# A change to a kernel

A Trainium2 kernel in raw Bass. Each change is traced through the code before it is run; then its result is given, and at the end why.

## The inputs

From the reference program:

~~~python
D_MODEL = 1024
BATCH = 1
SEQ = 512
DEPTH = 2
N_GROUPS = 4
GROUP_WIDTH = D_MODEL // N_GROUPS
D_MIX = N_GROUPS * GROUP_WIDTH
HEAD_DIM = 64
N_HEADS_G = GROUP_WIDTH // HEAD_DIM
RWKV_LORA = 32
RWKV_DECAY_SCALE = math.exp(-0.5)
RWKV_LNX_EPS = 64e-5
RWKV_IN = 3 * GROUP_WIDTH + 2 * RWKV_LORA
RWKV_COLS = RWKV_IN + GROUP_WIDTH
BRANCH_COLS = 4 * GROUP_WIDTH
W_IN_COLS = RWKV_COLS + 3 * BRANCH_COLS
CONV_WIDTH = 3
MOBA_BLOCK = 256
MOBA_TOPK = 3
MOBA_QBLOCK = 128
RET_CHUNK = 128
REL_BUCKETS = 32
REL_MAX_DIST = 128
NORM_EPS = 1e-6
kernel_name = "hymba_style_rwkv7_conv_moba_retnet_hybrid"
_drawn_inputs = setup_inputs
def setup_inputs(seed: int = 0) -> dict:
    key = jax.random.key(seed)
    ks = jax.random.split(key, 17)
    f32 = jnp.float32
    nrm = lambda k, shape: jax.random.normal(k, shape, f32)
    G, L = GROUP_WIDTH, RWKV_LORA
    return {
        "x": nrm(ks[0], (BATCH, SEQ, D_MODEL)),
        "norm_w": 1.0 + 0.02 * nrm(ks[1], (DEPTH, D_MODEL)),
        "w_in": nrm(ks[2], (DEPTH, D_MODEL, W_IN_COLS)) * D_MODEL ** -0.5,
        "w_out": nrm(ks[3], (DEPTH, D_MIX, D_MODEL)) * D_MIX ** -0.5,
        "rwkv_mu": jax.random.uniform(ks[4], (DEPTH, RWKV_IN), f32),
        "rwkv_w0": 0.5 * nrm(ks[5], (DEPTH, G)),
        "rwkv_w2": nrm(ks[6], (DEPTH, L, G)) * 0.5 * L ** -0.5,
        "rwkv_a0": 0.5 * nrm(ks[7], (DEPTH, G)),
        "rwkv_a2": nrm(ks[8], (DEPTH, L, G)) * 0.5 * L ** -0.5,
        "rwkv_k_k": 0.85 + 0.05 * nrm(ks[9], (DEPTH, G)),
        "rwkv_k_a": 1.0 + 0.05 * nrm(ks[10], (DEPTH, G)),
        "rwkv_r_k": 0.1 * nrm(ks[11], (DEPTH, N_HEADS_G, HEAD_DIM)),
        "rwkv_lnx_w": 1.0 + 0.02 * nrm(ks[12], (DEPTH, G)),
        "rwkv_lnx_b": 0.02 * nrm(ks[13], (DEPTH, G)),
        "conv_w": nrm(ks[14], (DEPTH, CONV_WIDTH, G)) * CONV_WIDTH ** -0.5,
        "rel_bias": 0.5 * nrm(ks[15], (REL_BUCKETS, N_HEADS_G)),
        "final_norm_w": 1.0 + 0.02 * nrm(ks[16], (D_MODEL,)),
    }
def setup_inputs(seed=0):
    import zlib
    import numpy as np
    out = dict(_drawn_inputs(seed))
    spreads = {}
    factors = {'rwkv_k_k': 8.0,
     'rwkv_lnx_w': 6.953,
     'rwkv_lnx_b': 6.882,
     'final_norm_w': 8.165,
     'rel_bias': 3.522}
    for name, (base, spread) in spreads.items():
        noise = np.random.default_rng([zlib.crc32(name.encode()), seed]).standard_normal(out[name].shape)
        drawn = base * np.exp(spread * noise) if base else spread * noise
        out[name] = __import__('jax').numpy.asarray(drawn.astype(out[name].dtype))
    for name, factor in factors.items():
        out[name] = (out[name] * factor).astype(out[name].dtype)
    return out
~~~

## The kernel

This version passes the check below. Parts that the changes do not touch are left out, as marked.

~~~python
import math
from contextlib import ExitStack
import numpy as np
import concourse.bass as bass
from concourse import mybir
F32 = mybir.dt.float32
F32R = mybir.dt.float32r
I32 = mybir.dt.int32
U8 = mybir.dt.uint8
ALU = mybir.AluOpType
ACT = mybir.ActivationFunctionType
AX_X = mybir.AxisListType.X
P = 128
DEPTH = 2
T = 512
# ... lines 16 to 53 left out
MU, W0, A0, KKP, KAP, RKP, LNW, LNB, CONVW, NORMW = 0, 7, 9, 11, 13, 15, 17, 19, 21, 27
N_ROWS, N_PAR = 27, 35
# ... lines 56 to 66 left out
PARTS = ((0, 1), (2,), (3,))
# ... lines 68 to 74 left out
    out, at = [], 0
# ... lines 76 to 81 left out
def layer_steps():
    s = [("norm",), ("k_pair",)]
    s += [("shift", "k0"), ("shift", "k1"), ("kk_input",), ("shift", "wa"), ("shift", "r0"), ("kk_square",),
          ("kk_norm",), ("lora_tanh",), ("shift", "r1"), ("lora",), ("shift", "v0"), ("decay_scan",), ("shift", "v1"),
          ("decay_exp",), ("factors", 0), ("gate", "rwkv", 0), ("factors", 1), ("gate", "rwkv", 1), ("factors", 2)]
    s += [("copy", "rq0"), ("copy", "rq1"), ("bonus",), ("rotate", "rq0"), ("scores", 0),
          ("copy", "rk0"), ("rotate", "rq1"), ("scores", 1), ("copy", "rk1"), ("rotate", "rk0"), ("to_rows", "v"), ("scores", 2),
          ("copy", "rv0"), ("rotate", "rk1"), ("scores", 3), ("copy", "rv1"), ("to_rows", "kap"), ("to_rows", "bet"), ("block_rows", 0),
          ("gate", "ret", 0), ("to_rows", "rv"), ("to_rows", "alp"), ("block_rows", 1), ("gate", "ret", 1), ("to_rows", "rk"),
# ... lines 91 to 93 left out
    slots = 2 * len(last)
    mid, after = [[] for _ in range(slots)], [[] for _ in range(slots)]
# ... lines 96 to 101 stand in the diff
                    (20, ("chunk_y",)), (21, ("ln_mean",)), (21, ("ln_square",)), (22, ("ln_var",))]:
        mid[i].append(step)
    for c in range(1, NCH - 1):
        mid[12 + c].insert(0, ("chain", c))
    after[9] += [("ret_root",), ("ret_recip", 0)]
    for u in range(UNITS + 1):
        if u > 0:
            mid[11 + 2 * u].append(("attend_turn", u - 1))
            after[11 + 2 * u].append(("attend_values", u - 1))
            if u % 3 == 0:
                after[11 + 2 * u].append(("attend_out", u // 3 - 1))
        if u < UNITS:
            after[11 + 2 * u].append(("attend_scores", u))
            mid[12 + 2 * u].append(("attend_norm", u))
    for i, step in [(10, ("ret_recip", 1)), (11, ("ret_recip", 2)), (12, ("ret_recip", 3)), (13, ("ret_finish", 0)), (14, ("ret_finish", 1)),
                    (21, ("conv_taps", 0)), (24, ("conv_taps", 1)), (22, ("ln_recip", 0)), (23, ("ln_recip", 1)), (25, ("ln_recip", 2)), (26, ("ln_recip", 3)),
                    (26, ("ln_scale", 0)), (27, ("ln_scale", 1)), (28, ("rwkv_finish", 0)), (29, ("rwkv_finish", 1)), (30, ("conv_out", 0))]:
        after[i].append(step)
    for i in range(slots):
        step, job = last[i // 2], project_name(last[i // 2])
        s += [("quarter", job, 2 * (i % 2))] + mid[i] + [("quarter", job, 2 * (i % 2) + 1)]
        if i < slots - 1:
            s += [step] * (i % 2) + after[i]
# ... lines 125 to 139 left out
    layer = []
# ... lines 141 to 228 left out
def trunk_kernel(nc, x, norm_w, w_in, w_out, rwkv_mu, rwkv_w0, rwkv_w2, rwkv_a0, rwkv_a2, rwkv_k_k,
# ... lines 230 to 234 left out
    for part, names in (("pro", pro), ("layer", per_layer), ("epi", epi)):
# ... lines 236 to 245 left out
    def locate(name, layer):
        part = "pro" if layer < 0 else "epi" if layer >= DEPTH else "layer"
        bank, nf, nr, readers = place[part, name]
        if part != "pro":
# ... lines 250 to 252 left out
    with ExitStack() as ctx:
        def sb(name, shape, dt=F32):
            return ctx.enter_context(nc.sbuf_tensor(name, shape, dt))
        bank = [ctx.enter_context(nc.psum_tensor(f"bank{i}", [P, 512], F32)) for i in range(8)]
        XY = sb("x_or_y", [P, KT, T])
        act_hi = sb("act_hi", [P, KT, T], F32R)
        act_lo = sb("act_lo", [P, KT, T], F32R)
        w_raw = sb("w_raw", [P, RAW, KT, P])
        w_hi = sb("w_hi", [P, HI, KT, P], F32R)
        w_lo = sb("w_lo", [P, LO, KT, P], F32R)
        PG = 1040
        pages = sb("pages", [P, 25 * PG])
        cst = sb("constants", [P, N_CONST])
        lmask = sb("level_mask", [P, 2, len(LEVELS), CH], U8)
        bias = sb("bias", [P, HEADS, T])
        par = sb("params", [P, DEPTH, N_PAR])
        der = sb("params_derived", [P, DEPTH, N_DER])
# ... lines 270 to 275 stand in the diff
            return page(i).rearrange("p (a t) -> p a t", a=2)
        def half(i, j):
            return pages[:, i * PG + 512 * j:i * PG + 512 * (j + 1)]
# ... lines 279 to 281 left out
        ident, head_mean, all_mean = const("ident"), const("head_mean"), const("all_mean")
        R, K, V, TH, TA, KN, PI = (pair(i) for i in (0, 1, 2, 3, 4, 5, 7))
        Pd = pages[:, 6 * PG:7 * PG].rearrange("p (a c t) -> p a c t", a=2, c=NCH)
        AR = pages[:, 8 * PG:8 * PG + 2048].rearrange("p (x a t) -> p x a t", x=2, a=2)
        WA = page(10)[:, 0:T]
# ... lines 287 to 310 left out
        Y1 = pair(24)
# ... lines 312 to 314 left out
        LNS, RY, RSQ = pair(11), pair(8), pair(24)
        sem = {}
        def s(name):
            if name not in sem:
                sem[name] = ctx.enter_context(nc.semaphore(name))
            return sem[name]
        bank_full = [s(f"bank{i}_full") for i in range(8)]
        bank_read = [s(f"bank{i}_read") for i in range(8)]
        SIGNALS = {
            "h_raw": KT, "h_hi": KT, "h_split": KT,
            "kk_sq": 2, "kk_unit": 2, "lora_in": 1, "decay_sum": 2,
# ... lines 326 to 332 stand in the diff
        def full(job, layer):
            b, nf, _, _ = locate(job, layer)
            return bank_full[b], nf + 1
        def read(job, layer, n=None):
            b, _, nr, readers = locate(job, layer)
            return bank_read[b], nr + (readers if n is None else n)
        def ps(job, layer):
            return bank[locate(job, layer)[0]]
# ... lines 341 to 346 left out
        def _(sp):
# ... lines 348 to 350 left out
            load(cst[:, a0:a1], consts[:, a0:a1], "const_a")
# ... lines 352 to 421 left out
            for layer in range(DEPTH):
                while i < (layer + 1) * n_stream:
# ... lines 424 to 442 left out
                    if j == TILES.index("mq0"):
                        sp.wait_ge(*full("rows_v1", layer))
                        for p in range(2):
                            sp.wait_ge(*read(f"bonus{p}", layer))
# ... lines 447 to 461 left out
        def _(pool):
# ... lines 463 to 465 left out
            pool.wait_ge(s("const_a"), 16)
# ... lines 467 to 486 left out
        def _(pe):
            mm = pe.matmul
            def begin(job, layer):
                b, nf, nr, _ = locate(job, layer)
                if nr > 0:
                    pe.wait_ge(bank_read[b], nr)
                return bank[b]
            def end(ins, job, layer):
                ins.then_inc(bank_full[locate(job, layer)[0]], 1)
            pe.wait_ge(s("const_a"), 16)
# ... lines 497 to 524 left out
            for layer in range(DEPTH):
# ... lines 526 to 556 left out
                def norm():
                    pe.wait_ge(s("rms"), layer + 1)
                    b = begin("rn", layer)
                    for t in range(NT):
                        ins = mm(b[:, t * P:(t + 1) * P], rms[:, t:t + 1].to_broadcast([P, P]), ident, start=True, stop=True)
                    end(ins, "rn", layer)
                    if layer == 0:
                        pe.wait_ge(s("par_loaded"), 16 * 10)
                        for l in range(DEPTH):
                            b = begin(f"params{l}", -1)
                            end(pe.transpose(b[:, 0:N_ROWS], par_rows[:, l, :], ident[0:N_ROWS, 0:N_ROWS]), f"params{l}", -1)
# ... lines 568 to 572 left out
                def shift(job):
# ... lines 574 to 580 left out
                    project(f"cc{p}")
                def conv_h(p):
# ... lines 583 to 595 stand in the diff
                        for z, r0 in (("zw", 0), ("za", LORA)):
                            b = begin(f"{z}{p}", layer)
# ... lines 598 to 606 stand in the diff
                        if what in ("mv", "rv"):
                            pe.wait_ge(*read(f"{what}{p}", layer))
                        elif what == "rk":
                            pe.wait_ge(*at("rotated", layer, 3 + p))
                        elif what == "v":
                            pe.wait_ge(*read(f"v{p}", layer))
                        else:
                            pe.wait_ge(*at({"kap": "kappa", "bet": "beta", "alp": "alpha"}[what], layer))
                        b = begin(f"rows_{what}{p}", layer)
                        for t in range(NT):
                            ins = pe.transpose(b[:, t * P:(t + 1) * P], src[:, p, t * P:(t + 1) * P], ident)
                        end(ins, f"rows_{what}{p}", layer)
                def scores(t):
                    if t == 0:
                        pe.wait_ge(*at("rho", layer))
                    for p in range(2):
                        for hh in range(2):
                            job = f"scores{t}{p}{hh}"
                            b = begin(job, layer)
# ... lines 626 to 687 left out
                def attend_values(u):
                    p, part = divmod(u, len(PARTS))
# ... lines 690 to 798 left out
                def retain_scores(p):
                    banks = [begin(f"rs{2 * p + hh}", layer) for hh in range(2)]
                    for c in range(NT):
                        ts = slice(c * P, (c + 1) * P)
                        for hh in range(2):
                            hr = slice(64 * hh, 64 * hh + 64)
                            ins = mm(banks[hh][:, ts], RK[hr, p, ts], RQ[hr, p, ts], start=True, stop=True)
                            if c == NT - 1:
                                end(ins, f"rs{2 * p + hh}", layer)
                def retain_values(p):
# ... lines 809 to 812 left out
                    yb = begin(f"ret_y{p}", layer)
                    for c in range(NT):
                        ts = slice(c * P, (c + 1) * P)
                        for hh in range(2):
                            h, hr = 2 * p + hh, slice(64 * hh, 64 * hh + 64)
                            mm(yb[hr, ts], rows["rv"][:, c, h * N:(h + 1) * N], RSB[:, hh, ts], start=c == 0, stop=False, skip_group_check=True)
                    for c in range(1, NT):
                        ts = slice(c * P, (c + 1) * P)
                        for hh in range(2):
                            hr = slice(64 * hh, 64 * hh + 64)
                            ins = mm(yb[hr, ts], RST[hr, p, c - 1, :], RQ[hr, p, ts], start=False, stop=c == NT - 1, skip_group_check=True)
                    end(ins, f"ret_y{p}", layer)
                def ln_mean():
                    for p in range(2):
                        pe.wait_ge(*read(f"y2{p}", layer))
                        b = begin(f"mean{p}", layer)
# ... lines 829 to 842 stand in the diff
                            product("out0", n)
                            product("out1", n)
                    elif m > 1:
# ... lines 846 to 851 left out
                run = dict(norm=norm, k_pair=k_pair, quarter=quarter, shift=shift, copy=copy, gate=gate, conv_c=conv_c, conv_h=conv_h,
                           conv_b=conv_b, kk_square=kk_square, lora=lora, bonus=bonus, to_rows=to_rows, scores=scores,
# ... lines 854 to 857 left out
                for name, *args in STEPS:
                    if name in run:
                        run[name](*args)
        @block.scalar
        def _(act):
            go = act.activation
            act.wait_ge(s("const_a"), 16)
            go(small[:, 24:25], const("eps")[:, 0:1], ACT.Sqrt)
# ... lines 866 to 868 left out
            for t in range(NT):
                act.wait_ge(s(f"x_loaded{t}"), 16)
                go(page(12), page(17 + t), ACT.Square, scale=D ** -0.5, accum_out=mean_sq[:, t:t + 1]).then_inc(s("x_mean"), 1)
                act.wait_ge(s("x_mean"), t + 1)
            go(root, mean_sq, ACT.Sqrt, bias=const("eps")[:, 0:1]).then_inc(s("root"), 1)
            for m in range(1, KT, 2):
                act.wait_ge(*full(f"x_in{m}", -1))
                go(XY[:, m, :], ps(f"x_in{m}", -1)[:, :], ACT.Copy).then_inc(done(f"x_in{m}", -1), 1)
            def weight_high(job, layer):
# ... lines 878 to 882 left out
                for a in range(2):
                    k = slice(a * KT // 2, (a + 1) * KT // 2)
                    go(w_hi[:, i % HI, k, :], w_raw[:, i % RAW, k, :], ACT.Copy).then_inc(s("w_high"), 1)
            def square_x(layer, m):
# ... lines 887 to 889 left out
                go(half(24, m % 2) if m > 0 else half(11, 0), XY[:, m, :], ACT.Square).then_inc(s("x_sq"), 1)
            for layer in range(DEPTH + 1):
                if layer > 0:
                    act.wait_ge(*full("stat", layer - 1))
                    go(root, ps("stat", layer - 1)[:, 0:NT], ACT.Sqrt, bias=const("eps")[:, 0:1]).then_inc(done("stat", layer - 1), 1)
                if layer == DEPTH:
# ... lines 896 to 898 left out
                    go(page(17 + t), page(17 + t), ACT.Copy, scale=rms[:, t:t + 1]).then_inc(s(f"scaled{t}"), 1)
                    break
                def norm():
                    for k in range(KT):
                        act.wait_ge(*at("h_raw", layer, k + 1))
                        go(act_hi[:, k, :], half(13 + k // 2, k % 2), ACT.Copy).then_inc(s("h_hi"), 1)
                def shift(job):
                    act.wait_ge(*full(job, layer))
                    dst = {"k": K, "r": R, "v": V}[job[0]][:, int(job[1]), :] if job != "wa" else WA
                    n = 64 if job == "wa" else P
                    c = MUC + MU_ROW[job]
                    if job == "k0":
                        if layer == 0:
                            for l in range(DEPTH):
                                act.wait_ge(*full(f"params{l}", -1))
                                go(par[:, l, 0:N_ROWS], ps(f"params{l}", -1)[:, 0:N_ROWS], ACT.Copy).then_inc(done(f"params{l}", -1), 1)
                        act.wait_ge(s("derived"), 5)
                    go(dst[0:n], ps(job, layer)[0:n, :], ACT.Identity, scale=der[0:n, layer, c:c + 1]).then_inc(done(job, layer), 1)
                    weight_high(job, layer)
# ... lines 918 to 923 stand in the diff
                        act.wait_ge(*full(f"kk{p}", layer))
                        go(KN[:, p, :], ps(f"kk{p}", layer)[:, :], ACT.Sqrt, scale=64.0).then_inc(done(f"kk{p}", layer), 1)
                def lora_tanh():
                    act.wait_ge(*read("wa", layer))
                    go(WA[0:LORA], WA[0:LORA], ACT.Tanh).then_inc(s("lora_in"), 1)
                def lora():
                    for p in range(2):
                        for z, dst, c in (("zw", TH, HW0), ("za", TA, HA0)):
                            act.wait_ge(*full(f"{z}{p}", layer))
                            go(dst[:, p, :], ps(f"{z}{p}", layer)[:, :], ACT.Tanh, scale=0.5, bias=der[:, layer, c + p:c + p + 1])\
                                .then_inc(done(f"{z}{p}", layer), 1)
                def decay_exp():
                    for p in range(2):
                        act.wait_ge(*at("decay_sum", layer, p + 1))
# ... lines 938 to 943 stand in the diff
                    act.wait_ge(*full(job, layer))
                    act.wait_ge(s("x_spill"), 16 * KT * (layer + 1))
                    go(XY[:, k, :], ps(job, layer)[:, :], ACT.Tanh, scale=0.5).then_inc(done(job, layer), 1)
                    weight_high(job, layer)
                def copy(job):
# ... lines 949 to 961 left out
                    go(dst, ps(job, layer)[:, :], ACT.Copy).then_inc(done(job, layer), 1)
                    weight_high(job, layer)
                def to_rows(what):
                    for p in range(2) if what != "rv" else ():
                        job = f"rows_{what}{p}"
# ... lines 967 to 973 left out
                        else:
                            if what == "mv":
                                act.wait_ge(*read(f"ret_ms{1}", layer))
                            go(rows[what][:, :, p * P:(p + 1) * P], src.rearrange("p (t c) -> p t c", t=NT), ACT.Copy).then_inc(done(job, layer), 1)
# ... lines 978 to 984 left out
                def attend_scores(u):
                    e = unit_first(u)
                    for hh in range(2):
                        for j, (qb, c0, w) in enumerate(unit_blocks(u)):
# ... lines 989 to 991 left out
                            go(pb, pb, ACT.Exp, bias=row_max[:, n:n + 1], accum_out=row_sum[:, n:n + 1]).then_inc(s("prob"), 1)
                def attend_turn(u):
                    w = sum(w for _, _, w in unit_blocks(u))
                    for hh in range(2):
                        act.wait_ge(*full(f"pt{u}_{hh}", layer))
                        go(PT[:, hh, 0:w], ps(f"pt{u}_{hh}", layer)[:, 0:w], ACT.Copy).then_inc(done(f"pt{u}_{hh}", layer), 1)
                def conv_b(p):
                    weight_high(f"cb{p}", layer)
                def conv_h(p):
                    weight_high(f"ch{p}", layer)
                    act.wait_ge(*read(f"ch{p}", layer))
                    act.wait_ge(*at("conv_pad", layer))
                    go(CA[:, p, :], CU[:, p, 0:T], ACT.Copy, scale=par[:, layer, CONVW + p:CONVW + p + 1]).then_inc(s("conv_tap"), 1)
                def conv_c(p):
# ... lines 1006 to 1008 left out
                    go(CU[:, p, 2:T + 2], ps(f"cc{p}", layer)[:, :], ACT.Copy).then_inc(done(f"cc{p}", layer), 1)
                    weight_high(f"cc{p}", layer)
                def chunk_b():
                    blocks = BA.rearrange("p (g o h) x i -> p o g h x i", o=2, h=HEADS)
                    for odd in range(2):
                        act.wait_ge(*full(f"b{odd}", layer))
                        go(blocks[:, odd, :, :, 0, :], ps(f"b{odd}", layer)[:, :].rearrange("p (g h c) -> p g h c", g=2, h=HEADS), ACT.Copy)\
                            .then_inc(done(f"b{odd}", layer), 1)
                def chunk_uw():
                    for t in range(NT):
                        act.wait_ge(*full(f"uw{t}", layer))
                        go(UW[:, t * HEADS:(t + 1) * HEADS, :, :],
                           ps(f"uw{t}", layer)[:, :].rearrange("p (m x i) -> p m x i", m=HEADS, x=2), ACT.Copy)\
                            .then_inc(done(f"uw{t}", layer), 1)
                def chunk_y1():
                    act.wait_ge(*at("y_ret", layer))
                    for c in range(2):
                        act.wait_ge(*full(f"y1{c}", layer))
                        for p in range(2):
                            ins = go(Y1[:, p, :].rearrange("p (t c i) -> p t c i", c=2, i=CH)[:, :, c, :],
                                     ps(f"y1{c}", layer)[:, p * 256:(p + 1) * 256].rearrange("p (t i) -> p t i", i=CH), ACT.Copy)
                        ins.then_inc(done(f"y1{c}", layer), 1)
                def retain_state():
                    if layer == 0:
                        act.wait_ge(s("const_b"), 16 * 4)
                    act.wait_ge(*full("ret_state", layer))
                    act.wait_ge(*at("rotated", layer))
                    go(RST, ps("ret_state", layer)[:, 0:2 * (NT - 1) * N].rearrange("p (a c i) -> p a c i", a=2, c=NT - 1), ACT.Copy)\
# ... lines 1037 to 1042 stand in the diff
                    act.wait_ge(*at("ln_scaled", layer, p + 1))
                    go(Y1[:, p, :], Y1[:, p, :], ACT.Identity, scale=par[:, layer, LNW + p:LNW + p + 1], bias=par[:, layer, LNB + p:LNB + p + 1])\
                        .then_inc(s("ln_affine"), 1)
# ... lines 1046 to 1051 stand in the diff
                        act.wait_ge(*full(f"var{p}", layer))
                        go(LNS[:, p, :], ps(f"var{p}", layer)[:, :], ACT.Sqrt, bias=const("eps")[:, 1:2]).then_inc(done(f"var{p}", layer), 1)
                def ret_root():
                    for p in range(2):
                        act.wait_ge(*read(f"ret_ms{p}", layer))
                        go(RSQ[:, p, :], RSQ[:, p, :], ACT.Sqrt).then_inc(s("ret_root"), 1)
                def split_y(k):
# ... lines 1059 to 1067 left out
                    go(act_hi[:, k, :], XY[:, k, :], ACT.Copy).then_inc(s("y_hi"), 1)
                def project_out(m):
                    weight_high(f"out{m}", layer)
# ... lines 1071 to 1077 stand in the diff
                           ln_square=ln_square, ln_scale=ln_scale, ln_var=ln_var, ret_root=ret_root, split_y=split_y, project_out=project_out)
                for name, *args in STEPS:
                    if name in run:
                        run[name](*args)
        @block.vector
        def _(dve):
            tt, ts, stt = dve.tensor_tensor, dve.tensor_scalar, dve.scalar_tensor_tensor
# ... lines 1085 to 1091 left out
            def reciprocal_of_root(layer):
                if layer > 0:
                    dve.wait_ge(*read("stat", layer - 1))
# ... lines 1095 to 1100 stand in the diff
                ins = dve.tensor_copy(bias_rows[:, :, start:stop], bias_table[:, bucket, :].unsqueeze(2).to_broadcast([P, HEADS, stop - start]))
            ins.then_inc(s("bias_rows"), 1)
# ... lines 1103 to 1107 left out
            def evacuate_row(m):
# ... lines 1109 to 1111 left out
                tt(out_rows[:, :, m * P:(m + 1) * P], ps(f"row{m}", DEPTH)[:, :].rearrange("p (t c) -> p t c", t=NT),
                   fnorm[:, m * P:(m + 1) * P].unsqueeze(1).to_broadcast([P, NT, P]), ALU.mult).then_inc(done(f"row{m}", DEPTH), 1)
            for layer in range(DEPTH + 1):
                def scaled(k):
                    stt(half(13 + k // 2, k % 2), XY[:, k, :], par[:, layer, NORMW + k:NORMW + k + 1], ps("rn", layer)[:, :], ALU.mult, ALU.mult)\
                        .then_inc(s("h_raw"), 1)
                def low(k):
                    dve.wait_ge(*at("h_hi", layer, k + 1))
                    ins = tt(act_lo[:, k, :], half(13 + k // 2, k % 2), act_hi[:, k, :].bitcast(F32), ALU.subtract)
                    ins.then_inc(s("h_split"), 1)
                def norm():
# ... lines 1123 to 1132 left out
                def derive():
                    for l in range(DEPTH):
                        dve.wait_ge(*read(f"params{l}", -1))
                    for c, n, src, a, b in ((MUC, 7, MU, -1.0, 1.0), (HW0, 2, W0, 0.5, 0.0), (HA0, 2, A0, 0.5, 0.0),
                                            (KA2, 2, KAP, 0.5, 0.0), (KA1, 2, KAP, -0.5, 1.0)):
                        ts(der[:, :, c:c + n], par[:, :, src:src + n], a, b, ALU.mult, ALU.add).then_inc(s("derived"), 1)
                    dve.wait_ge(s("derived"), 5)
                    dve.wait_ge(s("const_b"), 16 * 4)
                    link(dve.tensor_copy(lmask[:].rearrange("p a l c -> p (a l c)"), mask_words))
                if layer > 0:
                    reciprocal_of_root(layer)
                if layer == DEPTH:
                    dve.wait_ge(*read(f"row{KT - 1}", DEPTH))
                    dve.wait_ge(s("rms"), DEPTH + 1)
# ... lines 1147 to 1151 left out
                def shift(job):
                    dve.wait_ge(*read(job, layer, 1))
                    dst = {"k": K, "r": R, "v": V}[job[0]][:, int(job[1]), :] if job != "wa" else WA
                    n = 64 if job == "wa" else P
                    c = MU + MU_ROW[job]
# ... lines 1157 to 1162 stand in the diff
                    link(ts(KN, KN, 1e-12, None, ALU.max))
                    link(dve.reciprocal(KN, KN))
                    for p in range(2):
                        stt(KN[:, p, :], K[:, p, :], par[:, layer, KKP + p:KKP + p + 1], KN[:, p, :], ALU.mult, ALU.mult).then_inc(s("kk_unit"), 1)
                def decay_scan():
# ... lines 1168 to 1172 left out
                def factors(part):
                    flat = Pd.rearrange("p a c t -> p (a c) t")
                    chunks = lambda v: v.rearrange("p a (c t) -> p (a c) t", t=CH)
                    def placed(to, a, b, name):
                        to, a, b = (v.rearrange("p (b o x) t -> p b o x t", o=2, x=2) for v in (chunks(to), a, b))
                        tt(to[:, :, 0], a[:, :, 0], b[:, :, 0], ALU.mult).then_inc(s(name), 1)
                        for x in range(2):
                            tt(to[:, :, 1, 1 - x], a[:, :, 1, x], b[:, :, 1, x], ALU.mult).then_inc(s(name), 1)
                    if part == 0:
                        for p in range(2):
                            dve.wait_ge(*read(f"za{p}", layer))
                        for p in range(2):
                            c = mark(ts(KF[:, p, :], TA[:, p, :], der[:, layer, KA2 + p:KA2 + p + 1], der[:, layer, KA1 + p:KA1 + p + 1], ALU.mult, ALU.add))
                        dve.wait_ge(*at("kk_unit", layer))
                        dve.wait_ge(s("dve_step"), c)
                        mark(stt(TA, TA, 1.0, KN, ALU.add, ALU.mult))
                        mark(tt(K, K, KF, ALU.mult))
                    elif part == 1:
                        dve.wait_ge(*at("decay_exp", layer))
                        dve.wait_ge(s("dve_step"), n_step[0])
                        stt(TA, TA, -0.5, PI, ALU.mult, ALU.mult).then_inc(s("beta"), 1)
                        dve.wait_ge(*at("beta", layer))
                        tt(PI, K, PI, ALU.mult).then_inc(s("kappa"), 1)
                        dve.wait_ge(*at("pads", layer))
                        if layer == 0:
                            dve.wait_ge(s("cleared"), 32)
                        placed(AR[:, 0], chunks(KN), flat[:, :, 0:CH], "alpha")
                    else:
                        placed(AR[:, 1], chunks(R), flat[:, :, 1:CH + 1], "rho")
                        mark(dve.tensor_copy(w_end[:].rearrange("p a c -> p (a c)").unsqueeze(2), flat[:, :, CH:CH + 1]))
# ... lines 1203 to 1208 stand in the diff
                        stt(R[:, p, :], ps(f"bonus{p}", layer)[:, :], 64.0, V[:, p, :], ALU.mult, ALU.mult).then_inc(done(f"bonus{p}", layer), 1)
                def gate(group, p):
                    k = {"rwkv": 0, "conv": 2, "moba": 4, "ret": 6}[group] + p
# ... lines 1212 to 1214 left out
                def scores(t):
                    for p in range(2):
                        for hh in range(2):
                            job = f"scores{t}{p}{hh}"
                            dve.wait_ge(*full(job, layer))
                            tt(SC[:, slot(t, 2 * p + hh), :], ps(job, layer)[:, 0:256], const("score_mask"), ALU.mult).then_inc(done(job, layer), 1)
                def mask(level, transposed):
                    return lmask[:, transposed, LEVELS.index(level), :].unsqueeze(1).to_broadcast([P, 2 * HEADS, CH])
                def block_rows(part):
                    if part == 0:
# ... lines 1225 to 1228 left out
                    for i in range(*((1, 8), (8, 12), (12, BLK))[part]):
                        prod = AT_prod[:, 0:i, 0:i]
                        link(tt(prod, T_blk[:, 0:i, 0:i].rearrange("p j k -> p k j"), A_blk[:, 0:i, i].unsqueeze(1).to_broadcast([P, i, i]), ALU.mult))
# ... lines 1232 to 1244 left out
                def rotate(job):
# ... lines 1246 to 1255 left out
                    tt(dst, dst, raw, ALU.add).then_inc(s("rotated"), 1)
# ... lines 1257 to 1284 left out
                def conv_c(p):
                    if p == 0:
                        dve.wait_ge(*full("ret_y1", layer))
                        dve.memset(CU[:, :, 0:2], 0.0).then_inc(s("conv_pad"), 1)
                def conv_h(p):
                    dve.wait_ge(*full(f"ch{p}", layer))
                    dve.wait_ge(*read(f"cc{p}", layer))
                    tt(CU[:, p, 2:T + 2], CU[:, p, 2:T + 2], ps(f"ch{p}", layer)[:, :], ALU.mult).then_inc(done(f"ch{p}", layer), 1)
# ... lines 1293 to 1297 left out
                def conv_b(p):
                    dve.wait_ge(*full(f"cb{p}", layer))
                    tt(CA[:, p, :], CA[:, p, :], ps(f"cb{p}", layer)[:, :], ALU.mult).then_inc(done(f"cb{p}", layer), 1)
# ... lines 1301 to 1336 left out
                def chunk_y():
                    for c in range(2):
                        dve.wait_ge(*read(f"y1{c}", layer))
                    for p in range(2):
                        dve.wait_ge(*full(f"y2{p}", layer))
                        tt(Y1[:, p, CH:T], Y1[:, p, CH:T], ps(f"y2{p}", layer)[:, CH:T], ALU.add).then_inc(done(f"y2{p}", layer), 1)
# ... lines 1343 to 1364 left out
                def ln_mean():
                    for p in range(2):
                        dve.wait_ge(*full(f"mean{p}", layer))
                        tt(Y1[:, p, :], Y1[:, p, :], ps(f"mean{p}", layer)[:, :], ALU.subtract).then_inc(done(f"mean{p}", layer), 1)
                def ret_stat():
                    dve.wait_ge(s("ret_eps"), 16 * (layer + 1))
                    for p in range(2):
                        dve.wait_ge(*full(f"ret_ms{p}", layer))
                        tt(RSQ[:, p, :], ps(f"ret_ms{p}", layer)[:, :], eps_page[:, p * T:(p + 1) * T], ALU.add).then_inc(done(f"ret_ms{p}", layer), 1)
# ... lines 1374 to 1378 left out
                def ret_finish(p):
                    if p == 0:
                        dve.wait_ge(s("dve_step"), n_step[0])
                    dve.wait_ge(*read(f"ret_y{p}", layer))
                    link(tt(RY[:, p, :], RY[:, p, :], RSQ[:, p, :], ALU.mult))
                    finish_tile(6 + p, RY[:, p, :]).then_inc(s("y_ret"), 1)
                def ln_recip(i):
                    p, a = divmod(i, 2)
                    dve.wait_ge(*read(f"var{p}", layer))
                    v = LNS[:, p, a * T // 2:(a + 1) * T // 2]
                    mark(dve.reciprocal(v, v))
                def ln_scale(p):
                    dve.wait_ge(s("dve_step"), n_step[0])
                    y = Y1[:, p, :]
                    tt(y, y, LNS[:, p, :], ALU.mult).then_inc(s("ln_scaled"), 1)
                def rwkv_finish(p):
                    dve.wait_ge(*at("ln_affine", layer, p + 1))
                    link(tt(Y1[:, p, :], Y1[:, p, :], R[:, p, :], ALU.add))
                    finish_tile(p, Y1[:, p, :]).then_inc(s("y_rwkv"), 1)
                def split_y(k):
                    dve.wait_ge(*at("y_hi", layer, Y_ORDER.index(k) + 1))
                    tt(act_lo[:, k, :], XY[:, k, :], act_hi[:, k, :].bitcast(F32), ALU.subtract).then_inc(s("y_split"), 1)
                def project_out(m):
                    if m >= 2:
# ... lines 1403 to 1405 left out
                        tt(half(11, 0), half(11, 0), half(24, (m - 1) % 2), ALU.add).then_inc(s("sq_added"), 1)
                    dve.wait_ge(*full(f"out{m}", layer))
                    dve.wait_ge(s(f"x_back{m}"), 16 * (layer + 1))
                    tt(XY[:, m, :], XY[:, m, :], ps(f"out{m}", layer)[:, :], ALU.add).then_inc(done(f"out{m}", layer), 1)
# ... lines 1410 to 1416 stand in the diff
                           to_rows=to_rows, retain_state=retain_state, retain_scores=retain_scores, ln_mean=ln_mean, ret_stat=ret_stat, ret_recip=ret_recip, ret_finish=ret_finish,
                           ln_recip=ln_recip, ln_scale=ln_scale, rwkv_finish=rwkv_finish, split_y=split_y,
                           project_out=project_out, decay_exp=pads)
                for name, *args in STEPS:
                    if name in run:
                        run[name](*args)
def shape_constants():
# ... lines 1424 to 1426 left out
    c["head_mean"] = (i[:, None] // N == i[None, :] // N) / N
# ... lines 1428 to 1434 left out
    pos = np.arange(T)
# ... lines 1436 to 1448 left out
def bucket_runs():
    dist = T - 1 - np.arange(T)
# ... lines 1451 to 1454 left out
    starts = [0] + [i for i in range(1, T) if bucket[i] != bucket[i - 1]] + [T]
    return [(int(bucket[a]), a, b) for a, b in zip(starts, starts[1:])]
_INS = ["x", "norm_w", "w_in", "w_out", "rwkv_mu", "rwkv_w0", "rwkv_w2", "rwkv_a0", "rwkv_a2", "rwkv_k_k",
        "rwkv_k_a", "rwkv_r_k", "rwkv_lnx_w", "rwkv_lnx_b", "conv_w", "rel_bias", "final_norm_w"]
def kernel(**inputs):
# ... lines 1460 to 1466 stand in the diff
        arrays[f"in_{name}_dram"] = a
        args.append(nc.dram_tensor(f"in_{name}_dram", a.shape, mybir.dt.from_np(a.dtype), kind="ExternalInput").ap())
# ... lines 1469 to 1472 left out
    args.append(nc.dram_tensor("x_scratch", (KT, P, T), F32, kind="Internal").ap())
    args.append(nc.dram_tensor("bias_scratch", (HEADS, P, DIST + 1), F32, kind="Internal").ap())
    for n in ("a_scratch", "t_scratch", "tt_scratch"):
        args.append(nc.dram_tensor(n, (MATS, P, CH), F32, kind="Internal").ap())
    args.append(nc.dram_tensor("out_0_dram", (1, T, D), F32, kind="ExternalOutput").ap())
# ... lines 1478 to 1480 left out
~~~

## The check

Each version is built for the chip and then run in the instruction-level simulator with its race detector on. The run must end, and the outputs must be finite and agree with the reference within bounds. A version can fail by a data race, a semaphore race, a deadlock, NaN or inf, wrong values, a read of memory that it has not written, or a refusal by the build. The simulator fills memory that was never written with NaN and refuses most reads of bytes that still belong to an earlier tile.

## Change 1, to the kernel above

~~~diff
--- before.py
+++ after.py
@@ -96,6 +96,7 @@
     after[0] += [("retain_state",), ("retain_scores", 0)]
     after[2] += [("retain_values", 0), ("retain_out", 0), ("retain_scores", 1)]
     after[4] += [("retain_values", 1), ("retain_out", 1)]
+    after[5] += [("ret_low",)]
     for i, step in [(3, ("chunk_b",)), (INV0, ("inverse_x", 16)), (INV0 + 1, ("inverse_y", 16)), (INV0 + 2, ("inverse_yt", 16)),
                     (INV0 + 3, ("inverse_x", 32)), (INV0 + 4, ("inverse_yt", 32)), (9, ("ret_stat",)), (10, ("chunk_uw",)),
                     (11, ("chunk_gh",)), (12, ("to_rows", "mv")), (14, ("chunk_q",)), (17, ("chunk_y1",)),
@@ -270,6 +271,9 @@
         lora_w = sb("lora_w", [2 * LORA, DEPTH, G])
         small = sb("small", [P, 32])
         w_end = sb("chunk_decay", [P, 2, NCH])
+        stat_hi = sb("stat_hi", [P, 2, T], F32R)
+        stat_lo = sb("stat_lo", [P, 2, T], F32R)
+        mean_r = sb("head_mean_r", [P, P], F32R)
         def page(i, n=1):
             return pages[:, i * PG:(i + n - 1) * PG + 1024]
         def pair(i):
@@ -326,7 +330,8 @@
             "decay_exp": 4, "beta": 1, "kappa": 1, "alpha": 3, "rho": 3, "rkv": 2, "pads": 1, "blocks_done": 1, "ret_prefix": 1, "conv_tap": 2, "ln_scaled": 2, "ln_affine": 2,
             "rotated": 4, "logit_max": 16, "prob": 16, "prob_norm": 16, "first_state": 1, "ln_sq": 2,
             "ret_sq": 2, "ret_root": 2, "y_hi": KT, "y_split": KT, "y_conv": 2, "y_ret": 2, "y_rwkv": 2,
-            "conv_pad": 1,
+            "conv_pad": 1, "kk_high": 2, "kk_split": 2, "rkv_high": 2, "rkv_split": 2,
+            "ret_high": 2, "ret_split": 2, "ln_high": 2, "ln_split": 2,
         }
         def at(name, layer, n=None):
             return s(name), layer * SIGNALS[name] + (SIGNALS[name] if n is None else n)
@@ -583,13 +588,17 @@
                     project(f"ch{p}")
                 def conv_b(p):
                     project(f"cb{p}")
+                def split_mean(job, p):
+                    b = begin(job, layer)
+                    mm(b[:, :], mean_r[:, :], stat_hi[:, p, :], start=True, stop=False)
+                    end(mm(b[:, :], mean_r[:, :], stat_lo[:, p, :], start=False, stop=True), job, layer)
                 def kk_square():
                     if layer == 0:
                         pe.wait_ge(s("const_b"), 16 * 4)
-                    for p in range(2):
-                        pe.wait_ge(*at("kk_sq", layer, p + 1))
-                        b = begin(f"kk{p}", layer)
-                        end(mm(b[:, :], head_mean, KN[:, p, :], start=True, stop=True), f"kk{p}", layer)
+                        pe.wait_ge(s("mean_r"), 1)
+                    for p in range(2):
+                        pe.wait_ge(*at("kk_split", layer, p + 1))
+                        split_mean(f"kk{p}", p)
                 def lora():
                     pe.wait_ge(*at("lora_in", layer))
                     for p in range(2):
@@ -598,9 +607,8 @@
                             end(mm(b[:, :], lora_w[r0:r0 + LORA, layer, p * P:(p + 1) * P], WA[r0:r0 + LORA, :], start=True, stop=True), f"{z}{p}", layer)
                 def bonus():
                     for p in range(2):
-                        pe.wait_ge(*at("rkv", layer, p + 1))
-                        b = begin(f"bonus{p}", layer)
-                        end(mm(b[:, :], head_mean, R[:, p, :], start=True, stop=True), f"bonus{p}", layer)
+                        pe.wait_ge(*at("rkv_split", layer, p + 1))
+                        split_mean(f"bonus{p}", p)
                 def to_rows(what):
                     src = {"v": V, "kap": PI, "bet": TA, "alp": AR[:, 0], "mv": MVRAW, "rv": MVRAW, "rk": RK}[what]
                     for p in range(2):
@@ -829,14 +837,12 @@
                         end(mm(b[:, :], head_mean, Y1[:, p, :], start=True, stop=True), f"mean{p}", layer)
                 def ln_var():
                     for p in range(2):
-                        pe.wait_ge(*at("ln_sq", layer, p + 1))
-                        b = begin(f"var{p}", layer)
-                        end(mm(b[:, :], head_mean, LNS[:, p, :], start=True, stop=True), f"var{p}", layer)
+                        pe.wait_ge(*at("ln_split", layer, p + 1))
+                        split_mean(f"var{p}", p)
                 def ret_stat():
                     for p in range(2):
-                        pe.wait_ge(*at("ret_sq", layer, p + 1))
-                        b = begin(f"ret_ms{p}", layer)
-                        end(mm(b[:, :], head_mean, RSQ[:, p, :], start=True, stop=True), f"ret_ms{p}", layer)
+                        pe.wait_ge(*at("ret_split", layer, p + 1))
+                        split_mean(f"ret_ms{p}", p)
                 def project_out(m):
                     if m == 0:
                         for n in range(KT):
@@ -918,6 +924,9 @@
                 def kk_input():
                     for p in range(2):
                         act.wait_ge(*read(f"k{p}", layer))
+                        if layer > 0:
+                            act.wait_ge(*full(f"var{p}", layer - 1))
+                        go(stat_hi[:, p, :], K[:, p, :], ACT.Square, scale=par[:, layer, KKP + p:KKP + p + 1]).then_inc(s("kk_high"), 1)
                         go(KN[:, p, :], K[:, p, :], ACT.Square, scale=par[:, layer, KKP + p:KKP + p + 1]).then_inc(s("kk_sq"), 1)
                 def kk_norm():
                     for p in range(2):
@@ -938,6 +947,11 @@
                         src = TH[:, p, :].rearrange("p (c t) -> p c t", t=CH)
                         go(Pd[:, p, :, 1:CH + 1], src, ACT.Exp, scale=-0.5 * DECAY).then_inc(s("decay_exp"), 1)
                         go(PI[:, p, :], TH[:, p, :], ACT.Exp, scale=0.5 * DECAY).then_inc(s("decay_exp"), 1)
+                def factors(part):
+                    for p in range(2) if part == 2 else ():
+                        act.wait_ge(*full(f"kk{p}", layer))
+                        act.wait_ge(*at("rkv", layer, p + 1))
+                        go(stat_hi[:, p, :], R[:, p, :], ACT.Copy).then_inc(s("rkv_high"), 1)
                 def gate(group, p):
                     k = {"rwkv": 0, "conv": 2, "moba": 4, "ret": 6}[group] + p
                     job = f"{group}_g{p}"
@@ -1037,6 +1051,8 @@
                         .then_inc(done("ret_state", layer), 1)
                 def retain_out(p):
                     act.wait_ge(*full(f"ret_y{p}", layer))
+                    act.wait_ge(*full(f"bonus{p}", layer))
+                    go(stat_hi[:, p, :], ps(f"ret_y{p}", layer)[:, :], ACT.Square).then_inc(s("ret_high"), 1)
                     go(RSQ[:, p, :], ps(f"ret_y{p}", layer)[:, :], ACT.Square).then_inc(s("ret_sq"), 1)
                     go(RY[:, p, :], ps(f"ret_y{p}", layer)[:, :], ACT.Copy).then_inc(done(f"ret_y{p}", layer), 1)
                 def ln_scale(p):
@@ -1046,6 +1062,8 @@
                 def ln_square():
                     for p in range(2):
                         act.wait_ge(*read(f"mean{p}", layer))
+                        act.wait_ge(*full(f"ret_ms{p}", layer))
+                        go(stat_hi[:, p, :], Y1[:, p, :], ACT.Square).then_inc(s("ln_high"), 1)
                         go(LNS[:, p, :], Y1[:, p, :], ACT.Square).then_inc(s("ln_sq"), 1)
                 def ln_var():
                     for p in range(2):
@@ -1071,7 +1089,7 @@
                     square_x(layer, m)
                     if m == KT - 3:
                         go(small[:, 24:25], const("eps")[:, 0:1], ACT.Sqrt)
-                run = dict(norm=norm, shift=shift, kk_input=kk_input, kk_norm=kk_norm, lora_tanh=lora_tanh, lora=lora,
+                run = dict(norm=norm, shift=shift, kk_input=kk_input, kk_norm=kk_norm, lora_tanh=lora_tanh, lora=lora, factors=factors,
                            decay_exp=decay_exp, gate=gate, copy=copy, to_rows=to_rows,
                            inverse_x=inverse_x, attend_scores=attend_scores, attend_turn=attend_turn, conv_c=conv_c, conv_h=conv_h, conv_b=conv_b, chunk_b=chunk_b,
                            chunk_uw=chunk_uw, chunk_y1=chunk_y1, retain_state=retain_state, retain_out=retain_out,
@@ -1095,6 +1113,8 @@
                 else:
                     dve.wait_ge(s("root"), 1)
                 dve.reciprocal(rms, root).then_inc(s("rms"), 1)
+            dve.wait_ge(s("const_a"), 16)
+            dve.tensor_copy(mean_r[:, :], head_mean).then_inc(s("mean_r"), 1)
             dve.memset(bias_rows[:, :, T:DIST], MASKED)
             dve.wait_ge(s("bias_in"), 16)
             for bucket, start, stop in bucket_runs():
@@ -1157,6 +1177,11 @@
                     b = ps(job, layer)
                     stt(dst[0:n, 1:T], b[0:n, 0:T - 1], par[0:n, layer, c:c + 1], dst[0:n, 1:T], ALU.mult, ALU.add)\
                         .then_inc(done(job, layer), 1)
+                def stat_low(what, square):
+                    for p in range(2):
+                        dve.wait_ge(*at(f"{what}_high", layer, p + 1))
+                        dve.wait_ge(*at({"kk": "kk_sq", "rkv": "rkv", "ret": "ret_sq", "ln": "ln_sq"}[what], layer, p + 1))
+                        tt(stat_lo[:, p, :], square[:, p, :], stat_hi[:, p, :].bitcast(F32), ALU.subtract).then_inc(s(f"{what}_split"), 1)
                 def kk_norm():
                     for p in range(2):
                         dve.wait_ge(*read(f"kk{p}", layer))
@@ -1203,6 +1228,7 @@
                         dve.wait_ge(*at("rho", layer))
                         for p in range(2):
                             stt(R[:, p, :], R[:, p, :], par[:, layer, RKP + p:RKP + p + 1], K[:, p, :], ALU.mult, ALU.mult).then_inc(s("rkv"), 1)
+                        stat_low("rkv", R)
                 def bonus():
                     for p in range(2):
                         dve.wait_ge(*full(f"bonus{p}", layer))
@@ -1410,7 +1436,8 @@
                     if layer == DEPTH - 1:
                         for n in (m - 1, m) if m == KT - 1 else (m - 1,) if m > 0 else ():
                             evacuate_row(n)
-                run = dict(norm=norm, shift=shift, kk_norm=kk_norm, decay_scan=decay_scan, factors=factors, bonus=bonus,
+                run = dict(norm=norm, shift=shift, kk_input=lambda: stat_low("kk", KN), ret_low=lambda: stat_low("ret", RSQ),
+                           ln_square=lambda: stat_low("ln", LNS), kk_norm=kk_norm, decay_scan=decay_scan, factors=factors, bonus=bonus,
                            gate=gate, scores=scores, block_rows=block_rows, inverse_y=inverse_y, inverse_yt=inverse_yt, rotate=rotate,
                            attend_scores=attend_scores, attend_norm=attend_norm, attend_out=attend_out, conv_c=conv_c, conv_h=conv_h, conv_taps=conv_taps, conv_b=conv_b,
                            conv_out=conv_out, chunk_gh=chunk_gh, chunk_q=chunk_q, chain=chain, chunk_y=chunk_y,
@@ -1460,7 +1487,7 @@
     import numpy as _np
     import concourse.bacc as _bacc
     from concourse.bass_utils import run_bass_kernel_spmd as _run
-    nc = _bacc.Bacc("TRN2", target_bir_lowering=False, num_devices=1)
+    nc = _bacc.Bacc("TRN2", target_bir_lowering=False, num_devices=1, dynamic_dma_scratch_size=2048)
     arrays, args = {}, []
     def give(name, a):
         a = _np.ascontiguousarray(a)
~~~

### Trace

**Step 1. Hunks in order.**
- `layer_steps`: adds `("ret_low",)` at the head of `after[5]`.
- Allocation: `stat_hi` and `stat_lo`, each [128, 2, 512] F32R, and `mean_r`, [128, 128] F32R.
- SIGNALS: eight names, `kk/rkv/ret/ln` with `_high/_split`, 2 per layer each.
- PE: `split_mean` (two matmuls, one bank); `kk_square`, `bonus`, `ln_var` and `ret_stat` use it and wait on `*_split`; a new wait on `mean_r`.
- ACT: `kk_input`, `factors(2)`, `retain_out` and `ln_square` write `stat_hi`.
- DVE: the copy into `mean_r`; `stat_low` writes `stat_lo`, called at four steps.
- Builder: `dynamic_dma_scratch_size=2048`.

**Step 2. Step lists and deadlock.** Does `ret_low` come after its producers? `after[4]` holds `("retain_values", 1), ("retain_out", 1)`, and `after[5]` follows a later quarter. The consumer `ret_stat` is in `mid[9]`. So the STEPS order is retain_out(0), retain_out(1), ret_low, ret_stat.

For `kk_input`, the list is `k0`, `k1`, `kk_input`, `wa`, `r0`, `kk_square`. ACT needs `read(k{p})`, completed by DVE in the earlier shifts. DVE then waits for ACT in the same step, and PE comes later. For `factors(2)`, DVE increments `rkv` twice before calling `stat_low`, ACT waits for those increments, then DVE waits for `rkv_high`. The cycle would need `stat_low` ahead of the two increments; it stands after them.

For `ln_square`, `ln_mean` precedes it in `mid[21]`, and `ln_var` is in `mid[22]`. Every printed new wait points to an earlier step, or to an earlier half of the same step.

**Step 3. Counts.** `at(name, layer, n)` yields `2*layer + n`. At layer 0, p=0 waits for 1 and p=1 for 2; at layer 1 they wait for 3 and 4. ACT increments `kk_high` once per p, twice per layer. DVE increments `kk_split` likewise. The same holds for rkv, ret (one increment in each `retain_out(p)`) and ln. Each semaphore has one incrementing engine.

`split_mean` calls `end` once, on its second matmul, so `full` rises once per job as before. `mean_r` rises once to 1 and PE waits for 1.

**Step 4. Reuse of `stat_hi`.** Can ACT overwrite a half that PE or DVE still reads? The chain for half p is kk, rkv, ret, ln, then the next layer's kk:
- rkv: `act.wait_ge(*full(f"kk{p}", layer))`.
- ret: `act.wait_ge(*full(f"bonus{p}", layer))`.
- ln: `act.wait_ge(*full(f"ret_ms{p}", layer))`.
- next kk: `act.wait_ge(*full(f"var{p}", layer - 1))`, only for layer > 0, since layer 0 has no earlier user.

Each full count sits on the second matmul. The Trainium skill's TensorE page states that matmuls start and finish in program order, so the first matmul's read of `stat_hi` is over too. PE had waited for `*_split` p+1, incremented by DVE's subtraction, so DVE's read is over as well. Both readers are covered for every p and layer.

**Step 5. Reuse of `stat_lo`.** `stat_low` itself has no direct wait on PE. Before writing `stat_lo[:, p]` it waits for `{what}_high` p+1, and ACT raised that only after the previous job's full count. For ret p=1 at layer 0: PE finishes bonus1, ACT passes `full("bonus1")`, `ret_high` becomes 2, and DVE writes. That is transitive ordering through completions, so the old `stat_lo` has been consumed.

**Step 6. Source buffers after PE stopped reading them.** `KN`: ACT `kk_norm` rewrites it after `full(kk{p})`, which follows `kk_split`, hence DVE's read. `R`: DVE `bonus` rewrites it after `full(bonus{p})`, which follows both DVE's subtraction and, through `rkv_high`, ACT's copy. `RSQ`: DVE `ret_stat` rewrites it after `full(ret_ms{p})`. `LNS`: ACT `ln_var` rewrites it after `full(var{p})`.

On the producing side, `stat_low` waits for both the high copy and the source's own signal. That includes DVE's own `rkv`, which matters because the Trainium skill's VectorE page warns that the pipeline drain does not make a same-engine read-after-write safe. The lone `kk_sq` style waits on PE are gone, but PE no longer reads those buffers.

**Step 7. PSUM.** `retain_out` now reads bank `ret_y{p}` three times, all on ACT, with the `done` increment still on the last. `split_mean` begins with `begin`, which waits for earlier readers, then uses `start=True` and `start=False`. The output is 512 fp32 columns, exactly one bank. No second accumulation group opens between the two, because PE issues them back to back.

**Step 8. Operands and values.** Both matmul operands are F32R, as with `w_hi` and `act_hi`. `head_mean` holds 1/64 or 0, exact powers of two, so rounding into `mean_r` loses nothing. ACT writes the rounded square (for rkv a rounded copy of `R`), and DVE forms `square - hi` through `bitcast(F32)`, the form used for `act_lo`. Only the rounding of the residual is lost, which is small. For kk, ret and ln the hi copy and the full square come from the same function, input and scale, and for rkv the hi copy is taken from `R` itself, so the residual is consistent.

**Step 9. `mean_r` and its source.** DVE runs `dve.wait_ge(s("const_a"), 16)` and then copies `head_mean`. Does `const_a` bring in that column range? The load is `cst[:, a0:a1]`, and the lines fixing `a0` and `a1` are left out. A worrying hint: the old `kk_square` waited for `const_b` at 64 before reading `head_mean`, the first printed use.

That wait also precedes `lora`, which reads `lora_w` with no wait of its own printed there, so it may exist for other loads. `const_a` does cover `ident` and `eps`, since PE and ACT read them after that wait alone. The tie between `head_mean` and `const_b` is not established. This stays open; were the columns outside, DVE would race with the DMA.

The readers of `mean_r` are safe: PE waits for it once at layer 0, before the first `split_mean`, and later jobs follow in PE order.

**Step 10. Space.** New bytes per partition are 4096 + 4096 + 512 = 8704. The scratch falls from the 16 KiB carveout to 2048 bytes, freeing 14336, so net use falls. That scratch holds SWDGE descriptors. The pool block's body is left out, so whether any DMA needs a larger ring cannot be judged from the print.

**Step 11. Weighing.** All four users of the shared stat buffers are ordered in both directions, counts match, and no wait is circular. The riskiest new access is ACT's overwrite of `stat_hi` while PE may read it, closed by the `full(...)` waits of Step 4. The residual risks are the `const_a` range and the smaller scratch, both resting on unseen lines. The forecast is a pass, with that `head_mean` copy as the likeliest way to be wrong.

Verdict before the run: it passes the check (chance of passing: 69 in 100).

### Result

The version read memory that it had not written, or went out of bounds.

~~~text
RuntimeError: Attempt to read data for sbuf tensor constants (id: 13) accessed memory that's uninitialized
~~~

## Trying a fix

Step 9 left this open: the message's uninitialized read of `constants` (id 13) is the `head_mean` copy, guarded only by `const_a` at 16. A repair can wait for `const_b` at 64. `derive` already does, so moving the copy there adds no early wait that might deadlock unseen loads.

~~~diff
--- before.py
+++ after.py
@@ -1114,6 +1114,4 @@
                     dve.wait_ge(s("root"), 1)
                 dve.reciprocal(rms, root).then_inc(s("rms"), 1)
-            dve.wait_ge(s("const_a"), 16)
-            dve.tensor_copy(mean_r[:, :], head_mean).then_inc(s("mean_r"), 1)
             dve.memset(bias_rows[:, :, T:DIST], MASKED)
             dve.wait_ge(s("bias_in"), 16)
@@ -1159,4 +1157,5 @@
                     dve.wait_ge(s("derived"), 5)
                     dve.wait_ge(s("const_b"), 16 * 4)
+                    dve.tensor_copy(mean_r[:, :], head_mean).then_inc(s("mean_r"), 1)
                     link(dve.tensor_copy(lmask[:].rearrange("p a l c -> p (a l c)"), mask_words))
                 if layer > 0:
~~~

The copy now follows the same `const_b` count that PE used before reading `head_mean`. ACT's `k0` shift waits for `derived` at 5, so `derive` precedes the squares, and PE still waits for `mean_r` at 1; no circular wait appears. The call of `derive` is left out but likely runs once. The smaller DMA scratch and the new split operands remain untested, since the first fault stopped the run. Chance of passing: 83 in 100.

The patched version passed the check.

The run bears out that `const_b` at 64, the complete count printed, covers `head_mean`, and that the moved copy meets no deadlock; the patched version was not run on a chip. It cures the fault and keeps the change whole, giving up only the copy's early start. The `derived` wait orders the five parameter writes before ACT's squares, not the copy, which comes after them in `derive`; PE's wait for `mean_r` orders the copy before its use. That `derive` is called once stays a guess at left-out lines. A copy at layer 0 just before `stat_low("kk", KN)`, behind the same wait, would also be ordered.

## Why change 1 failed

The deciding rule is that a read needs the completed load of its own bytes: the Trainium skill's DMA page says data has landed only at that DMA's full completion count. Before the change, PE's layer-0 `const_b` wait in `kk_square` protected the first printed use, and later ones followed in PE order. On a chip the copy is made once, so every statistic through `mean_r` could use stale weights (not run).

The trace in hindsight. Step 9 reached the place and asked the right question, then left it open: "The tie between `head_mean` and `const_b` is not established." Step 11 then forecast a pass on it.

Step 9 excused the `const_b` wait by supposing it "may exist for other loads", naming `lora`. The printed order speaks against that excuse: the wait sits in `kk_square` under `if layer == 0:`, directly before the loop whose old matmul read `head_mean`, and `lora` is a separate, later step. PE had already waited for `const_a` at its start, so a second wait before `head_mean` is strong evidence that `const_a` does not bring it. The slice `a0:a1` also suggests that `const_a` carries only part of the table. The exact columns are not printed, but the weighing should have gone to a failure.

The ordering in Steps 4 to 6 agrees with the patched version, which keeps those lines and passes.

To carry over. When a change moves the first read of a constant to another engine or an earlier point, order the new read after the load that guarded the old first read, by the same wait or through another wait that follows it; a wait on an earlier load of another slice of the same tensor, as here, does not cover it.
